# A change to a kernel

A Trainium2 kernel in Tile for eight cores. Each change is traced through the code before it is run; then its result is given, and at the end why.

## The inputs

From the reference program:

~~~python
D_MODEL = 1024
BATCH = 1
SEQ = 256
DEPTH = 1
CTX_LEN = 256
GRID_W = 64
F_GROUPS = 4
F_GROUP_DIM = 128
F_DIM = F_GROUPS * F_GROUP_DIM
NQK_HEADS = 4
NV_HEADS = 8
DK = 128
DV = 128
QK_DIM = NQK_HEADS * DK
V_DIM = NV_HEADS * DV
QKV_DIM = 2 * QK_DIM + V_DIM
CONV_K = 3
CHUNK = 64
BETA_OFF = QKV_DIM
A_OFF = BETA_OFF + 2 * NV_HEADS
GDN_IN_COLS = A_OFF + 2 * NV_HEADS
Z_OFF = GDN_IN_COLS
F_OFF = Z_OFF + V_DIM
GA_OFF = F_OFF + F_DIM
GB_OFF = GA_OFF + D_MODEL
IN_COLS = GB_OFF + D_MODEL
N_EXPERTS = 32
TOP_K = 4
D_EXPERT = D_MODEL
SWIGLU_ALPHA = 1.702
SWIGLU_LIMIT = 7.0
MOE_BLOCK = 128
EPS = 1e-6
kernel_name = 'hybrid_fnet_gdn_moe_dit_block'
_drawn_inputs = setup_float32
def setup_float32(seed: int = 0) -> dict:
    key = jax.random.key(0)
    ks = jax.random.split(key, 32)
    D = D_MODEL
    nrm = lambda k, shape, s: jax.random.normal(k, shape, jnp.float32) * s
    dt = jnp.exp(jax.random.uniform(ks[11], (DEPTH, 2, NV_HEADS), jnp.float32, math.log(1e-3), math.log(1e-1)))
    return {
        'x': nrm(ks[0], (BATCH, SEQ, D), 1.0),
        'c': nrm(ks[1], (BATCH, D), 1.0),
        'ctx': nrm(ks[2], (BATCH, CTX_LEN, D), 1.0),
        'c_ctx': nrm(ks[3], (D,), 1.0),
        'w_mod': nrm(ks[4], (DEPTH, D, 6 * D), 0.5 * D ** -0.5),
        'b_mod': nrm(ks[5], (DEPTH, 6 * D), 0.02),
        'norm1_g': 1.0 + nrm(ks[6], (DEPTH, D), 0.05),
        'norm2_g': 1.0 + nrm(ks[7], (DEPTH, D), 0.05),
        'w_in': nrm(ks[8], (DEPTH, D, IN_COLS), D ** -0.5),
        'conv_w': nrm(ks[9], (DEPTH, CONV_K, CONV_K, QKV_DIM), 1.0 / CONV_K),
        'a_log': jnp.log(jax.random.uniform(ks[10], (DEPTH, 2, NV_HEADS), jnp.float32, 1.0, 16.0)),
        'dt_bias': dt + jnp.log(-jnp.expm1(-dt)),
        'gdn_norm_g': 1.0 + nrm(ks[12], (DEPTH, DV), 0.05),
        'w_fourier_out': nrm(ks[13], (DEPTH, F_DIM, D), F_DIM ** -0.5),
        'w_gdn_out': nrm(ks[14], (DEPTH, V_DIM, D), V_DIM ** -0.5),
        'w_merge_out': nrm(ks[15], (DEPTH, D, D), D ** -0.5),
        'w_router': nrm(ks[16], (DEPTH, D, N_EXPERTS), D ** -0.5),
        'b_router': nrm(ks[17], (DEPTH, N_EXPERTS), 0.01),
        'w_gate': nrm(ks[18], (DEPTH, N_EXPERTS, D, D_EXPERT), D ** -0.5),
        'b_gate': nrm(ks[19], (DEPTH, N_EXPERTS, D_EXPERT), 0.01),
        'w_up': nrm(ks[20], (DEPTH, N_EXPERTS, D, D_EXPERT), D ** -0.5),
        'b_up': nrm(ks[21], (DEPTH, N_EXPERTS, D_EXPERT), 0.01),
        'w_down': nrm(ks[22], (DEPTH, N_EXPERTS, D_EXPERT, D), D_EXPERT ** -0.5),
        'b_down': nrm(ks[23], (DEPTH, N_EXPERTS, D), 0.01),
        'final_norm_g': 1.0 + nrm(ks[24], (D,), 0.05),
    }
def setup_float32(seed=0):
    import zlib
    import numpy as np
    out = dict(_drawn_inputs(seed))
    spreads = {}
    factors = {'ctx': 4.506,
     'c_ctx': 5.917,
     'norm1_g': 3.125,
     'gdn_norm_g': 6.589,
     'b_router': 40.194,
     'b_gate': 64.0,
     'b_up': 64.0,
     'b_down': 64.0,
     'norm2_g': 6.104}
    for name, (base, spread) in spreads.items():
        noise = np.random.default_rng([zlib.crc32(name.encode()), seed]).standard_normal(out[name].shape)
        drawn = base * np.exp(spread * noise) if base else spread * noise
        out[name] = __import__('jax').numpy.asarray(drawn.astype(out[name].dtype))
    for name, factor in factors.items():
        out[name] = (out[name] * factor).astype(out[name].dtype)
    return out
def setup_inputs():
    return {k: jnp.asarray(v).astype(jnp.bfloat16) for k, v in setup_float32(0).items()}
~~~

## The kernel

This version passes the check below. Parts that the changes do not touch are left out, as marked.

~~~python
import numpy as np
import ml_dtypes
import concourse.bass as bass
import concourse.tile as tile
from concourse import mybir
BF = mybir.dt.bfloat16
F32 = mybir.dt.float32
ACT = mybir.ActivationFunctionType
ALU = mybir.AluOpType
AX = mybir.AxisListType
GROUPS = [list(range(8))]
D = 1024
EPS = 1e-6
CAP = 96
NW = 9
BETA_OFF, A_OFF = 2048, 2064
Z_OFF = 2080
F_OFF = Z_OFF + 1024
GA_OFF = F_OFF + 512
GB_OFF = GA_OFF + 1024
def input_shard_spec():
    c = ("core_a", "core_b", "hbm")
    return {
        "w_gate": (None, c, None, None),
        "w_up": (None, c, None, None),
        "w_down": (None, c, None, None),
        "b_gate": (None, c, None),
        "b_up": (None, c, None),
        "b_down": (None, c, None),
    }
def _consts():
    i = np.arange(128)
    J, I = np.meshgrid(i, i, indexing="ij")
    parts = [np.eye(128), (J <= I), (J >= I), (J < I)]
    for s in range(7):
        b = 1 << s
        same = (J // (2 * b)) == (I // (2 * b))
        low = same & (J // b % 2 == 1) & (I // b % 2 == 0)
        parts.append(-1.0 * low)
        parts.append(-1.0 * low.T)
    a = np.concatenate([np.asarray(p, np.float32) for p in parts], axis=1)
    return a.astype(ml_dtypes.bfloat16)
# ... lines 43 to 55 left out
def kernel(tc, ins, outs):
    nc = tc.nc
    pid = nc.partition_id()
    PE, DVE, SC, GP = nc.tensor, nc.vector, nc.scalar, nc.gpsimd
# ... lines 60 to 64 left out
    NB = {"b": 6, "f": 2}
    def S(shape, dt=BF, name=None, tag=None):
        uid[0] += 1
        if tag is None:
            return sb.tile(shape, dt, name=name or f"t{uid[0]}")
        return sb.tile(shape, dt, tag=tag, bufs=1, name=name or f"t{uid[0]}")
    class View:
        def __init__(self, ap, flat=None):
            self.ap_ = ap
            self.flat = flat
        def __getitem__(self, k):
            return self.ap_[k]
    def composite(name, shapes, size=8192, tag="wexp", bufs=NW):
        t = sb.tile([128, size], BF, tag=tag, bufs=bufs, name=name)
        out, off = [], 0
        for sh in shapes:
            dt = BF
            if sh[-1] is F32:
                dt, sh = F32, sh[:-1]
            n = int(np.prod(sh)) * (2 if dt is F32 else 1)
            a = flat = t[:, off:off + n]
            if dt is F32:
                a = a.bitcast(F32)
            nm = "abcde"[:len(sh)]
            if len(sh) > 1:
                a = a.rearrange("p (%s) -> p %s" % (" ".join(nm), " ".join(nm)), **dict(zip(nm, sh)))
            out.append(View(a, flat))
            off += n
        assert off <= size, (name, off)
        return out
    def PS(dt=F32, tag="b"):
        uid[0] += 1
        return pp.tile([128, 512 if dt == F32 else 1024], dt, tag=tag, bufs=NB[tag], name=f"p{uid[0]}")
    def dma(out, in_):
        return nc.sync.dma_start(out=out, in_=in_)
    hold = []
    def mm(out, lhsT, rhs, start, stop):
        if hold:
            i_ = PE.matmul(out, lhsT=lhsT, rhs=rhs, start=start, stop=stop)
            j_ = hold.pop()
            if j_.ins.engine != i_.ins.engine:
                after(i_, j_)
            else:
                tc.add_manual_dep(i_.ins, j_.ins.name,
                                  mybir.DependencyInfo(mybir.DependencyClass.NoSync, mybir.DependencyReason.DATA), reason="order")
            return i_
        return PE.matmul(out, lhsT=lhsT, rhs=rhs, start=start, stop=stop)
    def act(out, in_, func, **kw):
        return SC.activation(out, in_, func, **kw)
    def sigm(t):
        act(t, t, ACT.Exp, scale=-1.0)
        act(t, t, ACT.Ln, bias=1.0)
        act(t, t, ACT.Exp, scale=-1.0)
    def gather(dst, src, pat="R p f -> S p R f"):
        with tc.collective(replica_groups=GROUPS, shared_outs=[dst[:]], sems=1) as cc:
            (recv,) = cc.sems
            tr = cc.remote_dma_broadcast_einops(dst[:], src[:], remote_sem=recv, repeat=pat)
            cc.wait_inc(recv, 16, acquire=[dst[:]])
        return tr
    def order_after(i, j):
        tc.add_manual_dep(i.ins, j.ins.name,
                          mybir.DependencyInfo(mybir.DependencyClass.NoSync, mybir.DependencyReason.DATA), reason="order")
    def after(i, j):
        tc.add_manual_dep(i.ins, j.ins.name,
                          mybir.DependencyInfo(mybir.DependencyClass.Sync, mybir.DependencyReason.DATA), reason="order")
    EI = mybir.EngineType
    ms = tc.manual_schedule(engines={EI.Activation})
    ms.__enter__()
    LE, SL = "natural_log_exp_and_others", "silu_and_others"
    fl = "p a b -> p (a b)"
# ... lines 135 to 147 left out
    rn0, kT, qT, kv, U, E2, kED, G = composite(
        "midF", [(256, F32), (512,), (256,), (2, 4, 128), (2, 4, 128), (2, 4, 128), (2, 2, 4, 128), (2, 256)],
        6912, "midF", 1)
    IAt, QK, qE = composite("bigG", [(7, 2, 512), (2, 2, 128), (2, 256)])
    kE, kD = View(kED[:, 0]), View(kED[:, 1])
    SC.dma_start(out=x_t[:], in_=ins["x"][0].rearrange("(a p) d -> p a d", p=128))
    SC.preload_act_table_set(LE)
    rowE = S([32, 128])
    dma(rowE[0:8, :], ins["c"][0].rearrange("(k p) -> k p", p=128))
    dma(rowE[8:16, :], ins["c_ctx"][:].rearrange("(k p) -> k p", p=128))
    dma(rowE[16:24, :], ins["norm1_g"][0].rearrange("(k p) -> k p", p=128))
    ident = S([128, 128], name="ident")
    cst = S([128, 17, 128], name="cst_sb")
    cdv = cst_d[:, :].rearrange("p (a b) -> p a b", b=128)
    dma(ident[:], cdv[:, 0, :])
    ident = ident[:]
    ustrict = cst[:, 2, :]
    wmod = ins["w_mod"][0].rearrange("(k p) n -> p k n", p=128)
# ... lines 166 to 170 left out
    def wcols(t, off, n=128):
        return dma(t[:], win[:, :, bass.ds(off, n)])
# ... lines 173 to 187 left out
    for t_ in (Xt, Yt):
        GP.tensor_copy(t_[:].rearrange("p d (u i) -> p (d u) i", u=4), ident.unsqueeze(1).to_broadcast([128, 8, 128]))
    epsc = S([128, 1], F32)
    DVE.memset(epsc[:], EPS)
    qbias = S([128, 1], F32)
    DVE.memset(qbias[:], float(np.log(128.0 ** -0.5)))
    ones_bf = S([128, 128])
    DVE.memset(ones_bf[:], 1.0)
    ones_f = S([128, 128], F32)
    DVE.memset(ones_f[:], 1.0)
    iota = S([128, CAP])
    GP.iota(iota[:], pattern=[[1, CAP]], base=0, channel_multiplier=0, allow_small_or_imprecise_dtypes=True)
    iow = S([128, 256])
    GP.iota(iow[:, 0:128], pattern=[[0, 2], [1, 64]], base=0, channel_multiplier=0, allow_small_or_imprecise_dtypes=True)
    GP.iota(iow[:, 128:256], pattern=[[0, 4], [1, 32]], base=64, channel_multiplier=0, allow_small_or_imprecise_dtypes=True)
    pve = PS(BF)
    PE.transpose(pve[:, 0:24], rowE[0:24, :], ident[0:24, 0:24])
    PE.transpose(pve[:, 32:34], rowB[:], ident[0:2, 0:2])
    vE = S([128, 40], F32)
    DVE.tensor_copy(vE[:, 0:24], pve[:, 0:24])
# ... lines 208 to 210 left out
    sgc = S([128, 16], F32)
    act(sgc[:], vE[:, 0:16], ACT.Exp, scale=-1.0)
    DVE.tensor_scalar(out=sgc[:], in0=sgc[:], scalar1=1.0, scalar2=None, op0=ALU.add)
    DVE.reciprocal(out=sgc[:], in_=sgc[:])
    DVE.tensor_tensor(out=sgc[:], in0=sgc[:], in1=vE[:, 0:16], op=ALU.mult)
    sc = S([128, 2, 2, 8])
    sgv = sgc[:].rearrange("p (a b) -> p a b", a=2)
    DVE.tensor_copy(sc[:, 0], sgv)
    DVE.tensor_tensor(out=sc[:, 1], in0=sgv, in1=sc[:, 0], op=ALU.subtract)
    scv = sc[:].rearrange("p h s k -> p (h s) k")
    pm = PS()
# ... lines 222 to 226 left out
    DVE.tensor_copy(mh[:], pm[:, 0:8].rearrange("p (a b) -> p a b", b=4))
    DVE.tensor_tensor(out=m1[:], in0=mh[:, :, 0:2], in1=mh[:, :, 2:4], op=ALU.add)
    m1_i = DVE.tensor_tensor(out=m1[:], in0=m1[:], in1=bm1[:].unsqueeze(2).to_broadcast([128, 2, 2]), op=ALU.add)
    m1a = S([128, 8, 4], F32)
    gather(m1a, View(m1[:].rearrange(fl)))
    wv_i = wcols(wv, pid * 128 + 1024)
    after(wv_i, m1_i)
# ... lines 234 to 237 left out
    dma(dd[:], dd_d[:, :])
    lt = S([128, 2, 2, 128])
    dma(lt[:], lt_d[bass.ds(pid % 2, 1)].rearrange("h (b p) c j -> p (h b) c j", p=128))
    wcols(wga, pid * 128 + GA_OFF)
    wcols(wgb, pid * 128 + GB_OFF)
    dma(wm2[:], wmod[:, :, bass.ds(pid * 512 + 2048, 512)])
    rowL = S([77, 128])
    dma(rowL[0:4, :], ins["b_mod"][0, bass.ds(pid * 512 + 2048, 512)].rearrange("(j p) -> j p", p=128))
    dma(rowL[4:12, :], ins["norm2_g"][0].rearrange("(k p) -> k p", p=128))
    dma(rowL[12:44, :], ins["b_gate"][0].rearrange("e (k p) -> (e k) p", p=128))
    dma(rowL[44:76, :], ins["b_up"][0].rearrange("e (k p) -> (e k) p", p=128))
    dma(rowL[76:77, :], ins["norm2_g"][0:1, bass.ds(pid * 128, 128)])
    gn_sb = S([128, 128])
    dma(gn_sb[:], ins["gdn_norm_g"][0].partition_broadcast(128))
    fgo = S([128, 128])
    dma(fgo[:], ins["final_norm_g"][bass.ds(pid * 128, 128)].partition_broadcast(128))
    wfo, wgo, wmo = composite("outw", [(4, 128), (8, 128), (8, 128)], 2560, "outw", 1)
    dma(wfo[:], ins["w_fourier_out"][0].rearrange("(k p) n -> p k n", p=128)[:, :, bass.ds(pid * 128, 128)])
    dma(wgo[:], ins["w_gdn_out"][0].rearrange("(k p) n -> p k n", p=128)[:, :, bass.ds(pid * 128, 128)])
    dma(wmo[:], ins["w_merge_out"][0].rearrange("(k p) n -> p k n", p=128)[:, :, bass.ds(pid * 128, 128)])
    xs = S([128, 2, 128])
    dma(xs[:], ins["x"][0].rearrange("(a p) d -> p a d", p=128)[:, :, bass.ds(pid * 128, 128)])
    wro = S([128, 32])
    dma(wro[:], ins["w_router"][0, bass.ds(pid * 128, 128), :])
    brb = S([128, 32])
    dma(brb[:], ins["b_router"][0].partition_broadcast(128))
    wtiles = {}
    wdma = []
    def wsrc(e, m):
        return ins[("w_gate", "w_up", "w_down")[m]][0, e].rearrange("(k p) n -> p k n", p=128)
    def wload(idx):
        e, m = divmod(idx, 3)
        t = sb.tile([128, 8, 1024], BF, tag="wexp", bufs=NW, name=f"wexp{idx}")
        src = wsrc(e, m)
        for h in range(8):
            i = nc.sync.dma_start(out=t[:, h, :], in_=src[:, h, :])
            wdma.append(i)
            lag = 4 if idx < 4 else 3 if idx < 9 else 8
            if len(wdma) > lag:
                after(i, wdma[-1 - lag])
        wtiles[idx] = t
    for idx in range(3):
        wload(idx)
    m1v = m1a[:].rearrange("p r (j s) -> p (r j) s", s=2)
    gsc = S([128, 8, 2], F32)
    with tc.high_priority():
        DVE.tensor_scalar(out=gsc[:], in0=m1v[:, 8:16, :], scalar1=1.0, scalar2=None, op0=ALU.add)
        DVE.tensor_tensor(out=gsc[:], in0=gsc[:], in1=g1v.unsqueeze(2).to_broadcast([128, 8, 2]), op=ALU.mult)
    cw = S([128, 32], F32)
    pcw = PS(BF)
    PE.transpose(pcw[:, 0:27], cwr[:], ident[0:27, 0:27])
    DVE.tensor_copy(cw[:, 0:27], pcw[:, 0:27])
    for t in (1, 2):
        for w in range(9):
            (DVE if t == 1 else GP).tensor_scalar(out=dg[:, 9 * t + w, :], in0=ident, scalar1=cw[:, 9 * t + w:9 * t + w + 1],
                                                      scalar2=None, op0=ALU.mult)
    ss = S([128, 4], F32)
    rs = S([128, 4], F32)
    for st in (1, 0):
        src = x_t if st else ctx_t
        act(junk[:], src[:, 0, :], ACT.Square, accum_out=ss[:, 2 * st:2 * st + 1])
        DVE.scalar_tensor_tensor(out=junk2[:], in0=src[:, 1, :], scalar=1.0, in1=src[:, 1, :], op0=ALU.mult,
                                 op1=ALU.mult, accum_out=ss[:, 2 * st + 1:2 * st + 2])
        act(rs[:, 2 * st:2 * st + 2], ss[:, 2 * st:2 * st + 2], ACT.Ln, scale=1.0 / D, bias=epsc[:])
        act(rs[:, 2 * st:2 * st + 2], rs[:, 2 * st:2 * st + 2], ACT.Exp, scale=-0.5)
        for b in range(2):
            DVE.tensor_scalar(out=dgl[:, 2 * st + b, :], in0=ident, scalar1=rs[:, 2 * st + b:2 * st + b + 1], scalar2=None,
                              op0=ALU.mult)
            if st:
                DVE.scalar_tensor_tensor(out=dgl[:, 4 + b, :], in0=ident, scalar=rs[:, 2 + b:3 + b], in1=dgl[:, 2 + b, :],
                                         op0=ALU.mult, op1=ALU.subtract)
    def warm(n):
        pw = PS(tag="f")
        hold.append(last)
        for _ in range(n):
            mm(pw[:], ident, x_t[:, 0, 0:512], True, True)
    for st in (1, 0):
        src = x_t if st else ctx_t
        for k2 in range(4):
            pt = PS()
            for kk in range(2):
                k = 2 * k2 + kk
                for b in range(2):
# ... lines 321 to 323 left out
                    if st:
                        mm(o, lh, dgl[:, 4 + b, :], False, True)
            if st == 0 and k2 == 1:
                warm(12)
            for kk in range(2):
# ... lines 329 to 332 left out
                if kk == 1:
                    act(o, i_, ACT.Identity, scale=s1, bias=s2)
                else:
                    DVE.tensor_scalar(out=o, in0=i_, scalar1=s1, scalar2=s2, op0=ALU.mult, op1=ALU.add)
    wab = S([128, 8, 4])
    for r in range(4):
# ... lines 339 to 346 left out
    def conv(t, wt, tag, dep=None):
# ... lines 348 to 357 left out
        for w in range(9):
            dr, dc = divmod(w, 3)
            mm(pv[:, 256:512], dg[:, 9 * t + w, :], px[:, t, dr:dr + 4, dc:dc + 64], w == 0, w == 8)
        if t != 0:
# ... lines 362 to 365 left out
    DVE.tensor_scalar(out=beta[:], in0=abs_[:, 0:2, :], scalar1=-40.0, scalar2=None, op0=ALU.max)
    pvk = conv(1, wk, "b")
    ksx = slx[:, 0, :]
    DVE.tensor_scalar(out=ksx, in0=pvk[:], scalar1=-40.0, scalar2=None, op0=ALU.max)
    al_own = S([128, 2], F32)
    dt_own = S([128, 2], F32)
    DVE.tensor_copy(al_own[:].unsqueeze(2), al_sb[:, :, bass.ds(pid, 1)])
    DVE.tensor_copy(dt_own[:].unsqueeze(2), dtb_sb[:, :, bass.ds(pid, 1)])
    nea = S([128, 2], F32)
    act(nea[:], al_own[:], ACT.Exp)
    ya_ = S([128, 2, 4], F32)
    DVE.tensor_tensor(out=ya_[:], in0=abs_[:, 2:4, :], in1=dt_own[:].unsqueeze(2).to_broadcast([128, 2, 4]), op=ALU.add)
    nab = S([128, 2, 4], F32)
    DVE.scalar_tensor_tensor(out=nab[:], in0=ya_[:], scalar=-1.0, in1=ya_[:], op0=ALU.mult, op1=ALU.min)
# ... lines 380 to 385 left out
    DVE.scalar_tensor_tensor(out=lg[:], in0=ya_[:], scalar=0.0, in1=nab[:], op0=ALU.max, op1=ALU.add)
    DVE.scalar_tensor_tensor(out=lg[:], in0=lg[:], scalar=-1.0, in1=nea[:].unsqueeze(2).to_broadcast([128, 2, 4]),
                             op0=ALU.mult, op1=ALU.mult)
    lgs = S([128, 2, 2, 4])
    DVE.tensor_copy(lgs[:, 0], lg[:])
    DVE.tensor_tensor(out=lgs[:, 1], in0=lg[:], in1=lgs[:, 0], op=ALU.subtract)
# ... lines 392 to 402 left out
    DVE.tensor_tensor(out=ekd[:].rearrange(fl), in0=gcs[:, 8:16], in1=gcs[:, 0:8], op=ALU.subtract)
# ... lines 404 to 419 left out
    DVE.tensor_tensor(out=sqk[:], in0=silu[1], in1=silu[1], op=ALU.mult)
# ... lines 421 to 428 left out
    DVE.tensor_scalar(out=sqs[:, 0:4], in0=pss[:, 0:4], scalar1=EPS, scalar2=None, op0=ALU.add)
    DVE.reciprocal(out=rk2[:], in_=sqs[:, 0:4])
    DVE.tensor_tensor(out=br2[:], in0=beta[:], in1=rk2[:].unsqueeze(1).to_broadcast([128, 2, 4]), op=ALU.mult)
# ... lines 432 to 453 left out
    def fill0():
        SC.copy(out=kv[:, 0].rearrange(fl), in_=ptk[:, 0:512])
        for d in range(2):
            GP.tensor_tensor(out=kE[:, d], in0=kv[:, 0], in1=eg[:, d, :].unsqueeze(2).to_broadcast([128, 4, 128]), op=ALU.mult)
        pvv = conv(2, wv, "f", silk_i)
        act(silu[2], pvv[:], ACT.Silu)
    def fill1():
        for w in range(9):
            q_ = DVE.tensor_scalar(out=dg[:, w, :], in0=ident, scalar1=cw[:, w:w + 1], scalar2=None, op0=ALU.mult)
            order_after(q_, U_i)
        pvq = conv(0, wq, "f")
        act(silu[0][:, 256:512], pvq[:, 256:512], ACT.Silu)
        DVE.tensor_tensor(out=sqq[:], in0=silu[0][:, 256:512], in1=silu[0][:, 256:512], op=ALU.mult)
        pt = PS(BF, tag="f")
        for b in range(4):
            PE.transpose(pt[:, 128 * b:128 * b + 128], silu[2][:, 128 * b:128 * b + 128], ident)
        DVE.tensor_copy(kv[:, 1].rearrange(fl), pt[:, 0:512])
    def fill2():
        pz = PS(tag="f")
        for b in range(2):
            for k in range(8):
                mm(pz[:, 128 * b:128 * b + 128], uT[:, k, 256 + 128 * b:384 + 128 * b], wz[:, k, :], k == 0, k == 7)
        act(zr[:], pz[:, 0:256].rearrange("p (b c) -> p b c", b=2), ACT.Silu)
        GP.tensor_tensor(out=zg[:], in0=zr[:], in1=gn_sb[:].unsqueeze(1).to_broadcast([128, 2, 128]), op=ALU.mult)
        for d in range(2):
            GP.tensor_tensor(out=qE[:, d, :], in0=silu[0][:, 256:512], in1=ebc[:, d, :], op=ALU.mult)
# ... lines 480 to 489 left out
        DVE.tensor_scalar(out=bu1[:].rearrange(fl), in0=vL[:, 44:76], scalar1=1.0, scalar2=None, op0=ALU.add)
# ... lines 491 to 496 left out
        DVE.tensor_tensor(out=m2[:], in0=mh2[:, :, 0], in1=mh2[:, :, 1], op=ALU.add)
        DVE.tensor_tensor(out=m2[:], in0=m2[:], in1=vL[:, 0:4], op=ALU.add)
# ... lines 499 to 504 left out
        DVE.tensor_scalar(out=sqs[:, 4:6], in0=psq[:, 0:2], scalar1=EPS, scalar2=None, op0=ALU.add)
# ... lines 506 to 510 left out
        DVE.tensor_tensor(out=ekd[:], in0=ekd[:], in1=rkb, op=ALU.mult)
        DVE.tensor_tensor(out=bro[:], in0=beta[:], in1=rkb, op=ALU.mult)
# ... lines 513 to 541 left out
    def half(ap, b, t):
        return ap.rearrange("p (n t b) -> p n t b", t=2, b=b)[:, :, t, :]
    for s in range(7):
        B = 1 << s
        M = [IAt[:, s, d_, :] for d_ in range(2)]
# ... lines 547 to 556 left out
        for d_ in range(2):
# ... lines 558 to 562 left out
            if s < 6:
                pX[d_] = PS()
                mm(pX[d_][:, 0:256], ident, half(Xt[:, d_, :], B, d_), True, False)
                for u in range(4):
                    us = slice(128 * u, 128 * u + 128)
                    mm(pX[d_][:, 64 * u:64 * u + 64], Yt[:, d_, us], half(M[d_][:, us], B, d_), False, u == 3)
        for d_ in range(2):
            if s < 6:
                o = half(Xt[:, d_, :], B, d_)
                i_ = pX[d_][:, 0:256].rearrange("p (n b) -> p n b", b=B)
                DVE.tensor_copy(o, i_) if d_ else SC.copy(out=o, in_=i_)
            o = half(Yt[:, d_, :], B, 1 - d_)
            i_ = pY[d_][:, 0:256].rearrange("p (n b) -> p n b", b=B)
            SC.copy(out=o, in_=i_) if d_ else DVE.tensor_copy(o, i_)
        if s < len(fills):
            with tc.high_priority(offset=-200):
# ... lines 579 to 584 left out
    with tc.high_priority(offset=-600):
        pya = PS(tag="f")
        for g in range(4):
            mm(pya[:, 0:256], wfo[:, g, :], ffa[:, 2 * g:2 * g + 2, :].rearrange(fl), g == 0, g == 3)
        DVE.tensor_tensor(out=gya[:], in0=gab[:, 0, :], in1=pya[:, 0:256], op=ALU.mult)
    for d_ in range(2):
        for h in range(2):
# ... lines 592 to 597 left out
            for bb in range(2):
                b = 2 * h + bb
                if bb == 0:
                    act(uw[:, d_, b, :], pu[:, 0:256], ACT.Copy, scale=bro[:, d_, b:b + 1])
                else:
                    DVE.tensor_scalar(out=uw[:, d_, b, :], in0=pu[:, 256:512], scalar1=bro[:, d_, b:b + 1],
                                      scalar2=None, op0=ALU.mult)
    order = ((0, 1, 2, 3), (1, 0, 3, 2))
    AT = {}
    for i_ in (1, 2):
        for d_ in range(2):
            b = order[d_][i_]
            pa = PS()
            mm(pa[:, 0:128], uw[:, d_, b, 128:256], kD[:, d_, b, :], True, True)
            at = View(ATt[:, 2 * (i_ - 1) + d_, :])
            DVE.scalar_tensor_tensor(out=at[:], in0=ident, scalar=egt[:, d_, b:b + 1], in1=pa[:, 0:128],
                                     op0=ALU.mult, op1=ALU.subtract)
            AT[d_, b] = at
    Sst = {}
    for step in range(3):
        for d_ in range(2):
            b = order[d_][step]
            ps_ = PS()
            if step > 0:
                mm(ps_[:, 0:128], AT[d_, b][:], Sst[d_, step][:], True, False)
            mm(ps_[:, 0:128], kD[:, d_, b, :], uw[:, d_, b, 0:128], step == 0, True)
            s_ = View(Stt[:, 2 * step + d_, :])
            if d_ == 0:
                SC.copy(out=s_[:], in_=ps_[:, 0:128])
            else:
                DVE.tensor_copy(s_[:], ps_[:, 0:128])
            Sst[d_, step + 1] = s_
    for d_ in range(2):
        pgm = PS()
        for b in range(2):
            mm(pgm[:, 128 * b:128 * b + 128], uw[:, d_, 2 + b, 128:256], QK[:, d_, b, :], True, True)
        DVE.tensor_tensor(out=G[:, d_, :], in0=qE[:, d_, :], in1=pgm[:, 0:256], op=ALU.subtract)
    po = PS()
    for b in range(2):
        o_ = po[:, 128 * b:128 * b + 128]
        st_f, st_b = (2, 3) if b == 0 else (3, 2)
        mm(o_, QK[:, 0, b, :], uw[:, 0, 2 + b, 0:128], True, False)
        mm(o_, QK[:, 1, b, :], uw[:, 1, 2 + b, 0:128], False, False)
        mm(o_, G[:, 0, 128 * b:128 * b + 128], Sst[0, st_f][:], False, False)
        mm(o_, G[:, 1, 128 * b:128 * b + 128], Sst[1, st_b][:], False, True)
    so = S([128, 2], F32)
    oj = S([128, 256], tag="h1")
    for b in range(2):
        act(oj[:, 128 * b:128 * b + 128], po[:, 128 * b:128 * b + 128], ACT.Square, scale=rr[:, 4 + b:5 + b],
            accum_out=so[:, b:b + 1])
    ro = S([128, 2], F32)
    act(ro[:], so[:], ACT.Ln, scale=1.0 / 128, bias=epsc[:])
    act(ro[:], ro[:], ACT.Exp, scale=-0.5)
    DVE.tensor_tensor(out=ro[:], in0=ro[:], in1=rr[:, 4:6], op=ALU.mult)
    for b in range(2):
        DVE.scalar_tensor_tensor(out=yh[:, b, :], in0=po[:, 128 * b:128 * b + 128], scalar=ro[:, b:b + 1],
                                 in1=zg[:, b, :], op0=ALU.mult, op1=ALU.mult)
    pty = PS(BF)
    for b in range(2):
        PE.transpose(pty[:, 128 * b:128 * b + 128], yh[:, b, :], ident)
    yT = S([128, 256], tag="h2")
    DVE.tensor_copy(yT[:], pty[:, 0:256])
    yTa = S([128, 8, 256], name="yTa", tag="r0")
    gather(yTa, yT)
    m2g = m2a[:].rearrange("p r j -> p (r j)").rearrange("p (t k) -> p t k", t=4)
    own = S([128, 4], F32)
    DVE.tensor_copy(own[:].unsqueeze(2), m2g[:, :, bass.ds(pid, 1)])
    gs2 = S([128, 8], F32)
    DVE.tensor_scalar(out=gs2[:], in0=m2g[:, 2, :], scalar1=1.0, scalar2=None, op0=ALU.add)
    DVE.tensor_tensor(out=gs2[:], in0=gs2[:], in1=g2v, op=ALU.mult)
    sh2 = m2g[:, 1, :]
    gs2o = S([128, 1], F32)
    DVE.scalar_tensor_tensor(out=gs2o[:], in0=own[:, 2:3], scalar=1.0, in1=g2o, op0=ALU.add, op1=ALU.mult)
    wrf = S([128, 32], F32)
    DVE.tensor_copy(wrf[:], wro[:])
    plb = PS(tag="f")
    mm(plb[:, 0:32], own[:, 1:2].to_broadcast([128, 128]), wrf[:], True, True)
    msg = S([128, 98], F32)
    DVE.tensor_copy(msg[:, 66:98], plb[:, 0:32])
    wrs = S([128, 32], F32)
    DVE.tensor_scalar(out=wrs[:], in0=wrf[:], scalar1=gs2o[:], scalar2=None, op0=ALU.mult)
    dgg = S([128, 128], F32)
    DVE.tensor_scalar(out=dgg[:], in0=ident, scalar1=own[:, 3:4], scalar2=None, op0=ALU.mult)
    pgb = PS(tag="f")
    mm(pgb[:, 0:128], ones_f[:], dgg[:], True, True)
    g2b = S([128, 128], F32)
    DVE.tensor_copy(g2b[:], pgb[:, 0:128])
    pxs = PS(BF, tag="f")
    for b in range(2):
        PE.transpose(pxs[:, 128 * b:128 * b + 128], xs[:, b, :], ident)
    xTo = S([128, 256])
    DVE.tensor_copy(xTo[:], pxs[:, 0:256])
    pyb = PS()
    for h in range(8):
        mm(pyb[:, 0:256], wgo[:, h, :], yTa[:, h, :], h == 0, h == 7)
    mT = S([128, 256], tag="h2")
    tmp = S([128, 256], F32, tag="f1")
    DVE.tensor_tensor(out=tmp[:], in0=gab[:, 1, :], in1=pyb[:, 0:256], op=ALU.mult)
    DVE.tensor_tensor(out=mT[:], in0=tmp[:], in1=gya[:], op=ALU.add)
    mTa = S([128, 8, 256], name="mTa", tag="r1")
    gather(mTa, mT)
    pmg = PS()
    for k in range(8):
        mm(pmg[:, 0:256], wmo[:, k, :], mTa[:, k, :], k == 0, k == 7)
    x1f = S([128, 256], F32, tag="f2")
    DVE.scalar_tensor_tensor(out=x1f[:], in0=pmg[:, 0:256], scalar=own[:, 0:1], in1=xTo[:], op0=ALU.mult, op1=ALU.add)
    x1q = S([128, 256], F32, tag="f1")
    act(x1q[:], x1f[:], ACT.Square)
    plg = PS()
    for b in range(2):
        mm(plg[:, 40 * b:40 * b + 32], x1f[:, 128 * b:128 * b + 128], wrs[:], True, True)
        mm(plg[:, 40 * b + 32:40 * b + 33], x1q[:, 128 * b:128 * b + 128], ones_f[:, 0:1], True, True)
    DVE.tensor_copy(msg[:, 0:66].rearrange("p (a b) -> p a b", a=2),
                    plg[:, 0:80].rearrange("p (a b) -> p a b", a=2)[:, :, 0:33])
    x1T = S([128, 256], tag="h2")
    SC.copy(out=x1T[:], in_=x1f[:])
    px1 = PS(BF)
    for b in range(2):
        PE.transpose(px1[:, 128 * b:128 * b + 128], x1T[:, 128 * b:128 * b + 128], ident)
    x1o = S([128, 256])
    DVE.tensor_copy(x1o[:], px1[:, 0:256])
    lga, xe, Sr, Srx, Swx = composite("lateE", [(8, 98, F32), (2, 8, 2, CAP), (2, 4, CAP), (2, CAP), (2, 256)], 6400, "midE", 1)
    SwT, gate, up, sg, at_, bd, atx = composite(
        "lateF", [(4, 2, 256)] + [(8, CAP)] * 4 + [(1024,), (8, CAP)], 6912, "midF", 1)
    (Sw,) = composite("lateW", [(2, 4, 256)], 2560, "outw", 1)
    dma(bd[0:4, :], ins["b_down"][0])
    x1a = S([128, 8, 256], name="x1a", tag="r0")
    with tc.collective(replica_groups=GROUPS, shared_outs=[lga[:], x1a[:]], sems=2) as cc:
        s1_, s2_ = cc.sems
        cc.remote_dma_broadcast_einops(lga[:], msg[:], remote_sem=s1_, repeat="R p f -> S p R f")
        cc.remote_dma_broadcast_einops(x1a[:], x1o[:], remote_sem=s2_, repeat="R p f -> S p R f")
        cc.wait_inc(s1_, 16, acquire=[lga[:]])
        cc.wait_inc(s2_, 16, acquire=[x1a[:]])
    x1v = x1a[:].rearrange("p k (b d) -> p k b d", b=2)
    lsum = S([128, 98], F32)
    DVE.tensor_reduce(out=lsum[:], in_=lga[:].rearrange("p r c -> p c r"), axis=AX.X, op=ALU.add)
    lbias = S([128, 32], F32)
    DVE.tensor_tensor(out=lbias[:], in0=lsum[:, 66:98], in1=brb[:], op=ALU.add)
    lsv = lsum[:, 0:66].rearrange("p (a b) -> p a b", a=2)
    r2 = S([128, 2], F32)
    act(r2[:], lsv[:, :, 32], ACT.Ln, scale=1.0 / D, bias=epsc[:])
    act(r2[:], r2[:], ACT.Exp, scale=-0.5)
    lgt = S([128, 2, 32], F32)
    lgo = S([128, 2, 4], F32)
    top = S([128, 2, 8], F32)
    ntop = S([128, 2], F32)
    den = S([128, 2], F32)
    exo = S([128, 2, 4], F32)
    exj = S([128, 2, 4], F32)
    msk = S([128, 2, 4], F32)
    mskb = S([128, 2, 4])
    wgt = S([128, 2, 4], F32)
    wgs = S([128, 2, 4], F32)
    mr = S([128, 2, 4], F32)
    for b in range(2):
        DVE.scalar_tensor_tensor(out=lgt[:, b, :], in0=lsv[:, b, 0:32], scalar=r2[:, b:b + 1], in1=lbias[:],
                                 op0=ALU.mult, op1=ALU.add)
        DVE.max(out=top[:, b, :], in_=lgt[:, b, :])
    DVE.tensor_copy(lgo[:], lgt[:, :, bass.ds(pid * 4, 4)])
    DVE.tensor_scalar(out=ntop[:], in0=top[:, :, 0], scalar1=-1.0, scalar2=None, op0=ALU.mult)
    for b in range(2):
        DVE.tensor_scalar(out=msk[:, b, :], in0=lgo[:, b, :], scalar1=top[:, b, 3:4], scalar2=None, op0=ALU.is_ge)
        act(exj[:, b, :], top[:, b, 0:4], ACT.Exp, bias=ntop[:, b:b + 1], accum_out=den[:, b:b + 1])
        act(exo[:, b, :], lgo[:, b, :], ACT.Exp, bias=ntop[:, b:b + 1])
    DVE.tensor_copy(mskb[:], msk[:])
    DVE.tensor_tensor(out=mr[:], in0=msk[:], in1=r2[:].unsqueeze(2).to_broadcast([128, 2, 4]), op=ALU.mult)
    SC.preload_act_table_set(SL)
    ppos = PS()
    mm(ppos[:, 0:4], ustrict, mskb[:, 0, :], True, True)
    mm(ppos[:, 4:8], ustrict, mskb[:, 1, :], True, False)
    mm(ppos[:, 4:8], ones_bf[:], mskb[:, 0, :], False, True)
    mm(ppos[:, 8:12], ones_bf[:], mskb[:, 0, :], True, False)
    mm(ppos[:, 8:12], ones_bf[:], mskb[:, 1, :], False, True)
    pos = S([128, 8], F32)
    DVE.tensor_copy(pos[:], ppos[:, 0:8])
    for e in range(4):
        for b in range(2):
            DVE.tensor_scalar(out=Sr[:, b, e, :], in0=iota[:, 0:CAP], scalar1=pos[:, 4 * b + e:4 * b + e + 1],
                              scalar2=mr[:, b, e:e + 1], op0=ALU.is_equal, op1=ALU.mult)
    cnt = S([1, 5], mybir.dt.int32)
    cntf = S([1, 5], F32)
    DVE.tensor_copy(cntf[:, 0:4], ppos[0:1, 8:12])
    DVE.tensor_reduce(out=cntf[:, 4:5], in_=cntf[:, 0:4], axis=AX.X, op=ALU.max)
    DVE.tensor_copy(cnt[:], cntf[:])
    DVE.reciprocal(out=den[:], in_=den[:])
    for b in range(2):
        DVE.scalar_tensor_tensor(out=wgt[:, b, :], in0=exo[:, b, :], scalar=den[:, b:b + 1], in1=msk[:, b, :],
                                 op0=ALU.mult, op1=ALU.mult)
    DVE.tensor_scalar(out=wgs[:], in0=wgt[:], scalar1=1.0 / 1.702, scalar2=None, op0=ALU.mult)
    def modulated(o, i_, k, on_act):
        if on_act:
            act(o, i_, ACT.Identity, scale=gs2[:, k:k + 1], bias=sh2[:, k:k + 1])
        else:
            DVE.tensor_scalar(out=o, in0=i_, scalar1=gs2[:, k:k + 1], scalar2=sh2[:, k:k + 1], op0=ALU.mult, op1=ALU.add)
    n2 = 2 * CAP
    for ep in range(2):
        for kq in range(4):
            px_ = PS()
            for kk in range(2):
                for b in range(2):
                    mm(px_[:, n2 * kk:n2 * kk + n2], x1v[:, 2 * kq + kk, b, :], Sr[:, b, 2 * ep:2 * ep + 2].rearrange(fl),
                       b == 0, b == 1)
            for kk in range(2):
                modulated(xe[:, ep, 2 * kq + kk].rearrange(fl), px_[:, n2 * kk:n2 * kk + n2], 2 * kq + kk, kk % 2 == 1)
    for e in range(4):
        for b in range(2):
            DVE.tensor_scalar(out=Sw[:, b, e], in0=iow[:], scalar1=pos[:, 4 * b + e:4 * b + e + 1], scalar2=wgs[:, b, e:e + 1],
                              op0=ALU.is_equal, op1=ALU.mult)
    yes_ = S([128, 2, 2, 512], name="yes", tag="r1")
    def gate_up(e, xin, w2, at_):
        for m_ in range(2):
            dst, bia, lim = ((gate, bgf, 7.0), (up, bu1, 8.0))[m_]
            for hh in range(2):
                pg2 = PS(tag="bf"[m_])
                for h4 in range(4):
                    hc = 4 * hh + h4
                    for k in range(8):
                        mm(pg2[:, CAP * h4:CAP * h4 + CAP], w2[m_][:, k, 128 * hc:128 * hc + 128], xin(k), k == 0, k == 7)
                for h4 in range(4):
                    hc = 4 * hh + h4
                    DVE.tensor_scalar(out=dst[:, hc, :], in0=pg2[:, CAP * h4:CAP * h4 + CAP],
                                      scalar1=bia[:, e, hc:hc + 1], scalar2=lim, op0=ALU.add, op1=ALU.min)
                hs = slice(4 * hh, 4 * hh + 4)
                if m_ == 0:
                    act(sg[:, hs, :], gate[:, hs, :], ACT.Silu, scale=1.702)
                else:
                    DVE.scalar_tensor_tensor(out=at_[:, hs, :], in0=up[:, hs, :], scalar=-6.0, in1=sg[:, hs, :],
                                             op0=ALU.max, op1=ALU.mult)
    def down(w_, ye, at_):
        py = [PS(), PS()]
        for hc in range(8):
            for h in range(2):
                PE.matmul(py[0][64 * h:64 * h + 64, :], lhsT=at_[:, hc, 0:64], rhs=w_[:, hc, 512 * h:512 * h + 512],
                          start=hc == 0, stop=hc == 7, tile_position=(0, 64 * h))
        SC.copy(out=ye[:, 0, :], in_=py[0][:])
        for hp in range(4):
            for h in range(2):
                for o in range(2):
                    q = 32 * (2 * h + o)
                    PE.matmul(py[1][q:q + 32, :], lhsT=at_[:, 2 * hp + o, 64:CAP], rhs=w_[:, 2 * hp + o, 512 * h:512 * h + 512],
                              start=hp == 0, stop=hp == 3, tile_position=(0, q))
        DVE.tensor_copy(ye[:, 1, :], py[1][:])
    def combine(swt, ye, stop):
        for b in range(2):
            for v in range(2):
                for h in range(2):
                    r = slice(64 * h, 64 * h + 64)
                    PE.matmul(pout[2 * b + h][:], lhsT=swt(r, v, b), rhs=ye[r, v, :], start=False, stop=stop and v == 1,
                              tile_position=(64 * h, 0))
    def swap(dst, src):
        pst = PS(BF, tag="f")
        for v in range(2):
            for b in range(2):
                PE.transpose(pst[:, 256 * v + 128 * b:256 * v + 128 * b + 128], src[:, b, 128 * v:128 * v + 128], ident)
        return DVE.tensor_copy(dst, pst[:, 0:512])
    def extra(e, p, wx):
        ye = yes_[:, 1]
        flat = xe[:, 0].rearrange("p k a c -> p (k a c)")
        xex = flat[:, 0:8 * CAP].rearrange("p (k c) -> p k c", k=8)
        swx = flat[:, 8 * CAP:8 * CAP + 512]
        for b in range(2):
            q = posx[:, b:b + 1]
            DVE.tensor_scalar(out=q, in0=pos[:, 4 * b + e:4 * b + e + 1], scalar1=float(-CAP * p), scalar2=None, op0=ALU.add)
            DVE.tensor_scalar(out=Srx[:, b], in0=iota[:], scalar1=q, scalar2=mr[:, b, e:e + 1],
                              op0=ALU.is_equal, op1=ALU.mult)
            DVE.tensor_scalar(out=Swx[:, b], in0=iow[:], scalar1=q, scalar2=wgs[:, b, e:e + 1],
                              op0=ALU.is_equal, op1=ALU.mult)
        for kq in range(2):
            px_ = PS(tag="f")
            for kk in range(4):
                k = 4 * kq + kk
                for b in range(2):
                    mm(px_[:, CAP * kk:CAP * kk + CAP], x1v[:, k, b, :], Srx[:, b], b == 0, b == 1)
            for kk in range(4):
                k = 4 * kq + kk
                modulated(xex[:, k, :], px_[:, CAP * kk:CAP * kk + CAP], k, k % 2 == 1)
        swap(swx, Swx)
        gate_up(e, lambda k: xex[:, k, :], wx, atx)
        down(wx[2], ye, atx)
        combine(lambda r, v, b: swx[r, 256 * v + 128 * b:256 * v + 128 * b + 128], ye, False)
    posx = S([128, 2], F32)
    def overflow():
        cnts = [nc.values_load(cnt[0:1, e_:e_ + 1], min_val=0, max_val=256) for e_ in range(4)]
        wx = [sb.tile([128, 8, 1024], BF, tag="wexp", bufs=NW, name=f"wx{m_}") for m_ in range(3)]
        for e in range(4):
            with tc.If(cnts[e] > CAP):
                for m_ in range(3):
                    GP.dma_start(out=wx[m_][:], in_=wsrc(e, m_))
                extra(e, 1, wx)
                p = 2
                while CAP * p < 256:
                    with tc.If(cnts[e] > CAP * p):
                        extra(e, p, wx)
                    p += 1
    ats = [atx, at_]
    def gu(e):
        gate_up(e, lambda k: xe[:, e // 2, k, e % 2, :], [wtiles[3 * e], wtiles[3 * e + 1]], ats[e % 2])
    def dc(e):
        ye = yes_[:, e % 2]
        down(wtiles[3 * e + 2], ye, ats[e % 2])
        combine(lambda r, v, b: SwT[r, e, v, 128 * b:128 * b + 128], ye, e == 3)
    gu(0)
    wload(9)
    wload(10)
    wgb_ = S([128, 2, 4])
    DVE.tensor_copy(wgb_[:], wgt[:])
    pwt = PS(BF, tag="f")
    for b in range(2):
        PE.transpose(pwt[0:4, 128 * b:128 * b + 128], wgb_[:, b, :], ident)
    wtT = S([4, 256])
    DVE.tensor_copy(wtT[:], pwt[0:4, 0:256])
    swap(SwT[:, 0].rearrange(fl), Sw[:, :, 0])
    pout = [PS() for _ in range(4)]
    for e in range(1, 4):
        gu(e)
        i_ = swap(SwT[:, e].rearrange(fl), Sw[:, :, e])
        if e == 1:
            for b in range(2):
                for h in range(2):
                    mm(pout[2 * b + h][:], wtT[:, 128 * b:128 * b + 128], bd[0:4, 512 * h:512 * h + 512], True, False)
        dc(e - 1)
        if e == 1:
# ... lines 920 to 925 left out
        if e == 1:
            for j_ in li:
                if j_.ins.engine == EI.PE:
                    hold.append(j_)
    send = View(sb.tile([128, 8192], BF, tag="wexp", bufs=NW, name="send")[:, 0:2048].rearrange(
        "p (s b d) -> p s b d", s=8, b=2))
    GP.memset(send[:, 0, 0, 0:2], 0.0)
    def last_():
        dc(3)
        for h in range(2):
            for b in range(2):
                o = send[:, 4 * h:4 * h + 4, b, :]
                i_ = pout[2 * b + h][:].rearrange("p (s d) -> p s d", s=4)
                if b == 0:
                    DVE.tensor_copy(o, i_)
                else:
                    SC.copy(out=o, in_=i_)
    with tc.If(cmx > CAP, preferred_fallthrough_block=False) as cmp_:
        overflow()
        last_()
    with cmp_.Else():
        last_()
    SC.preload_act_table_set(LE)
    rv = S([128, 8, 256], name="rv", tag="r1")
    with tc.collective(replica_groups=GROUPS, shared_outs=[rv[:]], sems=1) as cc:
        (recv,) = cc.sems
        cc.remote_dma_broadcast_einops(rv[:], send[:].rearrange("p s b d -> p s (b d)"), remote_sem=recv,
                                       rearrange="R p S f -> S p R f")
        cc.wait_inc(recv, 16, acquire=[rv[:]])
    pfin = PS()
    for r in range(8):
        mm(pfin[:, 0:256], ident, rv[:, r, :], r == 0, r == 7)
    x2f = S([128, 2, 128], F32, tag="f2")
    DVE.tensor_tensor(out=x2f[:], in0=pfin[:, 0:256].rearrange("p (b d) -> p b d", b=2),
                      in1=g2b[:].unsqueeze(1).to_broadcast([128, 2, 128]), op=ALU.mult)
    DVE.tensor_tensor(out=x2f[:], in0=x2f[:], in1=x1o[:].rearrange("p (b d) -> p b d", b=2), op=ALU.add)
    x2 = S([128, 260])
    s3p = S([128, 2], F32)
    oj2 = S([128, 256], tag="h1")
    for b in range(2):
        act(oj2[:, 128 * b:128 * b + 128], x2f[:, b, :], ACT.Square, accum_out=s3p[:, b:b + 1])
    DVE.tensor_tensor(out=x2[:, 0:256].rearrange("p (b d) -> p b d", b=2), in0=x2f[:],
                      in1=fgo[:].unsqueeze(1).to_broadcast([128, 2, 128]), op=ALU.mult)
    DVE.tensor_copy(x2[:, 256:258], s3p[:])
    DVE.tensor_tensor(out=x2[:, 258:260], in0=s3p[:], in1=x2[:, 256:258], op=ALU.subtract)
    x2a = S([128, 8, 260], name="x2a", tag="r0")
    gather(x2a, x2)
    x2v = x2a[:, :, 0:256].rearrange("p k (b d) -> p b k d", b=2)
    s3 = S([128, 2], F32)
    DVE.tensor_reduce(out=s3[:], in_=x2a[:, :, 256:260].rearrange("p r (h c) -> p c h r", h=2), axis=AX.XY, op=ALU.add)
    r3 = S([128, 2], F32)
    act(r3[:], s3[:], ACT.Ln, scale=1.0 / D, bias=epsc[:])
    act(r3[:], r3[:], ACT.Exp, scale=-0.5)
    ot = S([128, 2, 8, 128], name="ot", tag="r1")
    od = outs[0][0].rearrange("(a p) d -> p a d", p=128)
    act(ot[:, 0], x2v[:, 0], ACT.Copy, scale=r3[:, 0:1])
    DVE.tensor_scalar(out=ot[:, 1], in0=x2v[:, 1], scalar1=r3[:, 1:2], scalar2=None, op0=ALU.mult)
    for b in (1, 0):
        nc.sync.dma_start(out=od[:, b, :], in_=ot[:, b].rearrange("p k d -> p (k d)"))
    ms.__exit__(None, None, None)
    psp.__exit__(None, None, None)
    sbp.__exit__(None, None, None)
~~~

## The check

Each version is built for the chip and then run in the instruction-level simulator with its race detector on. The run must end, and the outputs must be finite and agree with the reference within bounds. A version can fail by a data race, a semaphore race, a deadlock, NaN or inf, wrong values, a read of memory that it has not written, or a refusal by the build. The simulator fills memory that was never written with NaN and refuses most reads of bytes that still belong to an earlier tile. Tile gives a tile its slot at its first write; tiles of one tag take their slots in the order in which the code first writes them, while other ready work may be reordered; a deadlock over slots is found when the kernel is built.

## Change 1, to the kernel above

~~~diff
--- before.py
+++ after.py
@@ -259,6 +259,8 @@
     dma(xs[:], ins["x"][0].rearrange("(a p) d -> p a d", p=128)[:, :, bass.ds(pid * 128, 128)])
     wro = S([128, 32])
     dma(wro[:], ins["w_router"][0, bass.ds(pid * 128, 128), :])
+    wra = S([128, 8, 32])
+    dma(wra[:], ins["w_router"][0].rearrange("(k p) e -> p k e", p=128))
     brb = S([128, 32])
     dma(brb[:], ins["b_router"][0].partition_broadcast(128))
     wtiles = {}
@@ -670,18 +672,18 @@
     DVE.scalar_tensor_tensor(out=gs2o[:], in0=own[:, 2:3], scalar=1.0, in1=g2o, op0=ALU.add, op1=ALU.mult)
     wrf = S([128, 32], F32)
     DVE.tensor_copy(wrf[:], wro[:])
+    shl = S([128, 2, 8])
+    DVE.tensor_copy(shl[:, 0], sh2)
+    DVE.tensor_tensor(out=shl[:, 1], in0=sh2, in1=shl[:, 0], op=ALU.subtract)
     plb = PS(tag="f")
-    mm(plb[:, 0:32], own[:, 1:2].to_broadcast([128, 128]), wrf[:], True, True)
-    msg = S([128, 98], F32)
-    DVE.tensor_copy(msg[:, 66:98], plb[:, 0:32])
+    for k in range(8):
+        for h in range(2):
+            mm(plb[:, 0:32], shl[:, h, k:k + 1].to_broadcast([128, 128]), wra[:, k, :], k + h == 0, k + h == 8)
+    msg = S([128, 66], F32)
+    lbias = S([128, 32], F32)
+    DVE.tensor_tensor(out=lbias[:], in0=plb[:, 0:32], in1=brb[:], op=ALU.add)
     wrs = S([128, 32], F32)
     DVE.tensor_scalar(out=wrs[:], in0=wrf[:], scalar1=gs2o[:], scalar2=None, op0=ALU.mult)
-    dgg = S([128, 128], F32)
-    DVE.tensor_scalar(out=dgg[:], in0=ident, scalar1=own[:, 3:4], scalar2=None, op0=ALU.mult)
-    pgb = PS(tag="f")
-    mm(pgb[:, 0:128], ones_f[:], dgg[:], True, True)
-    g2b = S([128, 128], F32)
-    DVE.tensor_copy(g2b[:], pgb[:, 0:128])
     pxs = PS(BF, tag="f")
     for b in range(2):
         PE.transpose(pxs[:, 128 * b:128 * b + 128], xs[:, b, :], ident)
@@ -707,7 +709,7 @@
     for b in range(2):
         mm(plg[:, 40 * b:40 * b + 32], x1f[:, 128 * b:128 * b + 128], wrs[:], True, True)
         mm(plg[:, 40 * b + 32:40 * b + 33], x1q[:, 128 * b:128 * b + 128], ones_f[:, 0:1], True, True)
-    DVE.tensor_copy(msg[:, 0:66].rearrange("p (a b) -> p a b", a=2),
+    DVE.tensor_copy(msg[:].rearrange("p (a b) -> p a b", a=2),
                     plg[:, 0:80].rearrange("p (a b) -> p a b", a=2)[:, :, 0:33])
     x1T = S([128, 256], tag="h2")
     SC.copy(out=x1T[:], in_=x1f[:])
@@ -716,10 +718,10 @@
         PE.transpose(px1[:, 128 * b:128 * b + 128], x1T[:, 128 * b:128 * b + 128], ident)
     x1o = S([128, 256])
     DVE.tensor_copy(x1o[:], px1[:, 0:256])
-    lga, xe, Sr, Srx, Swx = composite("lateE", [(8, 98, F32), (2, 8, 2, CAP), (2, 4, CAP), (2, CAP), (2, 256)], 6400, "midE", 1)
+    lga, xe, Sr, Srx, Swx = composite("lateE", [(8, 66, F32), (2, 8, 2, CAP), (2, 4, CAP), (2, CAP), (2, 256)], 6400, "midE", 1)
     SwT, gate, up, sg, at_, bd, atx = composite(
         "lateF", [(4, 2, 256)] + [(8, CAP)] * 4 + [(1024,), (8, CAP)], 6912, "midF", 1)
-    (Sw,) = composite("lateW", [(2, 4, 256)], 2560, "outw", 1)
+    Sw, g2t = composite("lateW", [(2, 4, 256), (512,)], 2560, "outw", 1)
     dma(bd[0:4, :], ins["b_down"][0])
     x1a = S([128, 8, 256], name="x1a", tag="r0")
     with tc.collective(replica_groups=GROUPS, shared_outs=[lga[:], x1a[:]], sems=2) as cc:
@@ -729,11 +731,21 @@
         cc.wait_inc(s1_, 16, acquire=[lga[:]])
         cc.wait_inc(s2_, 16, acquire=[x1a[:]])
     x1v = x1a[:].rearrange("p k (b d) -> p k b d", b=2)
-    lsum = S([128, 98], F32)
+    dgg = View(mTa[:].rearrange(fl)[:, 0:1024].rearrange("p (k c) -> p k c", k=8))
+    pgb = PS()
+    for k in range(8):
+        DVE.tensor_scalar(out=dgg[:, k], in0=ident, scalar1=m2g[:, 3, k:k + 1], scalar2=None, op0=ALU.mult)
+        h, q = divmod(k, 4)
+        PE.matmul(pgb[64 * h:64 * h + 64, 128 * q:128 * q + 128], lhsT=ones_bf[:, 0:64], rhs=dgg[:, k], start=True, stop=True,
+                  tile_position=(0, 64 * h))
+    DVE.tensor_copy(g2t[:], pgb[:])
+    pgd = [PS(), PS()]
+    for h in range(2):
+        PE.matmul(pgd[h][0:4, :], lhsT=ident[:, 64 * h:64 * h + 1].to_broadcast([128, 4]), rhs=g2t[:], start=True, stop=True)
+        DVE.tensor_tensor(out=bd[0:4, 512 * h:512 * h + 512], in0=bd[0:4, 512 * h:512 * h + 512], in1=pgd[h][0:4, :], op=ALU.mult)
+    lsum = S([128, 66], F32)
     DVE.tensor_reduce(out=lsum[:], in_=lga[:].rearrange("p r c -> p c r"), axis=AX.X, op=ALU.add)
-    lbias = S([128, 32], F32)
-    DVE.tensor_tensor(out=lbias[:], in0=lsum[:, 66:98], in1=brb[:], op=ALU.add)
-    lsv = lsum[:, 0:66].rearrange("p (a b) -> p a b", a=2)
+    lsv = lsum[:].rearrange("p (a b) -> p a b", a=2)
     r2 = S([128, 2], F32)
     act(r2[:], lsv[:, :, 32], ACT.Ln, scale=1.0 / D, bias=epsc[:])
     act(r2[:], r2[:], ACT.Exp, scale=-0.5)
@@ -829,14 +841,14 @@
             for h in range(2):
                 PE.matmul(py[0][64 * h:64 * h + 64, :], lhsT=at_[:, hc, 0:64], rhs=w_[:, hc, 512 * h:512 * h + 512],
                           start=hc == 0, stop=hc == 7, tile_position=(0, 64 * h))
-        SC.copy(out=ye[:, 0, :], in_=py[0][:])
+        DVE.tensor_tensor(out=ye[:, 0, :], in0=py[0][:], in1=g2t[:], op=ALU.mult)
         for hp in range(4):
             for h in range(2):
                 for o in range(2):
                     q = 32 * (2 * h + o)
                     PE.matmul(py[1][q:q + 32, :], lhsT=at_[:, 2 * hp + o, 64:CAP], rhs=w_[:, 2 * hp + o, 512 * h:512 * h + 512],
                               start=hp == 0, stop=hp == 3, tile_position=(0, q))
-        DVE.tensor_copy(ye[:, 1, :], py[1][:])
+        DVE.tensor_tensor(out=ye[:, 1, :], in0=py[1][:], in1=g2t[:], op=ALU.mult)
     def combine(swt, ye, stop):
         for b in range(2):
             for v in range(2):
@@ -954,34 +966,30 @@
         cc.wait_inc(recv, 16, acquire=[rv[:]])
     pfin = PS()
     for r in range(8):
-        mm(pfin[:, 0:256], ident, rv[:, r, :], r == 0, r == 7)
-    x2f = S([128, 2, 128], F32, tag="f2")
-    DVE.tensor_tensor(out=x2f[:], in0=pfin[:, 0:256].rearrange("p (b d) -> p b d", b=2),
-                      in1=g2b[:].unsqueeze(1).to_broadcast([128, 2, 128]), op=ALU.mult)
-    DVE.tensor_tensor(out=x2f[:], in0=x2f[:], in1=x1o[:].rearrange("p (b d) -> p b d", b=2), op=ALU.add)
+        mm(pfin[:, 0:256], ident, rv[:, r, :], r == 0, False)
+    mm(pfin[:, 0:256], ident, x1o[:], False, True)
     x2 = S([128, 260])
-    s3p = S([128, 2], F32)
+    s3p = x2[:, 256:260].bitcast(F32)
     oj2 = S([128, 256], tag="h1")
     for b in range(2):
-        act(oj2[:, 128 * b:128 * b + 128], x2f[:, b, :], ACT.Square, accum_out=s3p[:, b:b + 1])
-    DVE.tensor_tensor(out=x2[:, 0:256].rearrange("p (b d) -> p b d", b=2), in0=x2f[:],
+        act(oj2[:, 128 * b:128 * b + 128], pfin[:, 128 * b:128 * b + 128], ACT.Square, accum_out=s3p[:, b:b + 1])
+    DVE.tensor_tensor(out=x2[:, 0:256].rearrange("p (b d) -> p b d", b=2), in0=pfin[:, 0:256].rearrange("p (b d) -> p b d", b=2),
                       in1=fgo[:].unsqueeze(1).to_broadcast([128, 2, 128]), op=ALU.mult)
-    DVE.tensor_copy(x2[:, 256:258], s3p[:])
-    DVE.tensor_tensor(out=x2[:, 258:260], in0=s3p[:], in1=x2[:, 256:258], op=ALU.subtract)
     x2a = S([128, 8, 260], name="x2a", tag="r0")
     gather(x2a, x2)
     x2v = x2a[:, :, 0:256].rearrange("p k (b d) -> p b k d", b=2)
     s3 = S([128, 2], F32)
-    DVE.tensor_reduce(out=s3[:], in_=x2a[:, :, 256:260].rearrange("p r (h c) -> p c h r", h=2), axis=AX.XY, op=ALU.add)
+    DVE.tensor_reduce(out=s3[:], in_=x2a[:, :, 256:260].bitcast(F32).rearrange("p r c -> p c r"), axis=AX.X, op=ALU.add)
     r3 = S([128, 2], F32)
     act(r3[:], s3[:], ACT.Ln, scale=1.0 / D, bias=epsc[:])
     act(r3[:], r3[:], ACT.Exp, scale=-0.5)
     ot = S([128, 2, 8, 128], name="ot", tag="r1")
     od = outs[0][0].rearrange("(a p) d -> p a d", p=128)
-    act(ot[:, 0], x2v[:, 0], ACT.Copy, scale=r3[:, 0:1])
     DVE.tensor_scalar(out=ot[:, 1], in0=x2v[:, 1], scalar1=r3[:, 1:2], scalar2=None, op0=ALU.mult)
-    for b in (1, 0):
-        nc.sync.dma_start(out=od[:, b, :], in_=ot[:, b].rearrange("p k d -> p (k d)"))
+    nc.sync.dma_start(out=od[:, 1, :], in_=ot[:, 1].rearrange("p k d -> p (k d)"))
+    act(ot[:, 0, 0:4], x2v[:, 0, 0:4], ACT.Copy, scale=r3[:, 0:1])
+    DVE.tensor_scalar(out=ot[:, 0, 4:8], in0=x2v[:, 0, 4:8], scalar1=r3[:, 0:1], scalar2=None, op0=ALU.mult)
+    nc.sync.dma_start(out=od[:, 0, :], in_=ot[:, 0].rearrange("p k d -> p (k d)"))
     ms.__exit__(None, None, None)
     psp.__exit__(None, None, None)
     sbp.__exit__(None, None, None)
~~~

### Trace

1. Diff in order.
 - `wra` [128,8,32] BF, a new untagged tile filled by DMA on sync.
 - Router bias: `shl` [128,2,8], 16 matmuls into `plb` (tag f), `msg` cut to 66 columns, `lbias` moved earlier, F32 `dgg`/`pgb`/`g2b` removed.
 - `msg[:]` write; `lga` (8,66,F32); `lateW` gains `g2t` (512).
 - After the collective: `dgg` as a view of `mTa` (tag r1), `pgb` and two `pgd` (tag b), `g2t` written, `bd` scaled in place, `lsum` 66 wide.
 - `down`: one SC copy and one DVE copy become DVE multiplies by `g2t`.
 - Tail: `x1o` enters `pfin` by matmul, `x2f` is removed, `s3p` becomes an F32 view of `x2`, `s3` reads it back, the output is split.

2. Does the bias group open and close once? `start` is `k + h == 0`, so only (0,0). A middle trip, k=3 h=1, gives 4: neither flag. `stop` is `k + h == 8`, so only (7,1). The group is alone in its tile over columns 0:32. The first matmul overwrites and the other 15 add.

3. Are the values those of the old sum? `m2g` has flat index 8t+k and t=1 is `sh2`, as `modulated` uses it, so feature 128k+p sits at [p,k]. `wra` is loaded with `(k p) e -> p k e`, the same feature order. Formerly each core computed its own 128 features and the eight were summed through columns 66:98 of `lga`. Now every core sums all 1024 features itself. The pair `shl[:,0]`, `shl[:,1]` is the high part and the remainder; both are written by DVE before the matmuls. Both matmul operands are BF. `lbias` adds `brb` once, before its reader `lgt`. Equal sum.

4. Composite sizes. `lateE`: 8·66·2=1056, plus 3072, 768, 192, 512, is 5600, under 6400. `lateW`: 2048+512=2560, exactly the assert's limit `off <= size`. The F32 view begins at offset 0. SBUF growth is small: `wra` is 512 bytes per partition, while F32 `dgg` and `g2b` of 512 bytes each go. No space concern.

5. Does `msg` match its message? The write reshapes 66 as 2×33, from `plg` columns 0:33 and 40:73. `lsv` uses the same 2×33 form, and column 32 is the square sum. Every element of `msg` is written, and the broadcast shapes are [128,66] into [128,8,66].

6. Is `mTa` free to be overwritten by `dgg`? Peers fill it in `gather(mTa, mT)`, whose `cc.wait_inc(recv, 16, acquire=[dst[:]])` precedes its readers. The last old reader is the `pmg` loop, k=7. The DVE writes to columns 0:1024 come later in code on the same tile, so Tile orders them behind the PE reads of those columns. The next r1 tile, `yes_`, is first written in `down(0)`. Before that, `pgb` reads the view and is copied to `g2t`, and `down` reads `g2t`. No cycle and no unordered remote write.

7. `pgb` by hand. k=0: h=0,q=0, partitions 0–63, columns 0:128. k=3: columns 384:512. k=4: h=1,q=0, partitions 64–127. k=7: the last quarter. `ones_bf[:, 0:64]` gives M=64, which agrees with column tile 64h. Does `start=True` at q=1 damage q=0? The Trainium skill's PSUM page says such a matmul clears bits, not data, over bank and quadrants; nothing accumulates afterwards. All 128×512 words are written before the copy.

8. Does `g2t` meet the layout of `ye`? `g2t[64h+i,d]` is gate 512h+d. `py[0]` rows 64h hold output columns 512h onward. `py[1]` rows q=32(2h+o) are 0,32 for h=0 and 64,96 for h=1. Both halves agree. Each multiply has one PSUM input and one SBUF input, so the skill's one-PSUM-input limit on VectorE holds.

9. `bd`. The lhsT `ident[:, 64h]` broadcast to four columns picks row 64h of `g2t`, so `pgd[h][0:4]` is gates 512h..512h+511. `bd` was filled by `dma(bd[0:4, :], ...)` on the same tile, so the DVE multiply waits for it, and the `pout` matmul comes after. Its slot (midF) is freed by earlier GDN work, so the DVE wait has no path back to itself. Expert output and bias are both gated now, each once.

10. PSUM slots. `pgb`, `pgd[0]`, `pgd[1]` take b slots after `px1` and each is emptied by a DVE read before `ppos` and the `px_` sequence need turnover. Later b use is four `pout` plus two `py`, six of six, as `NB` allows. Tag f loses one user.

11. Removed waits. The deleted `SC.copy` in `down` was one read of `py[0]`; the DVE multiply is now its reader and the producer of `ye[:, 0, :]`, which `combine` reads. The `tc.If` arms use the same function. Nothing waited on the copy alone.

12. The tail: is the gate dropped or doubled? `x2f` was `pfin*g2b + x1o`; now `rv` is already gated and `x1o` joins with `start=False, stop=True`, after r=7 with `False`. `x1o` is token-major [128,256], like `rv[:, r, :]`, so the identity keeps it. `x1o` is untagged and still whole. ACT and DVE both read `pfin`'s bank; Tile serializes same-bank pairs of engines.

13. `s3p`: byte offset 512 in `x2`, a multiple of 4, two F32 words in four BF elements. Two `accum_out` writes fill both, and DVE fills 0:256, so the gather reads only written bytes. On receipt, row stride 260 BF is 130 F32, and the bitcast slice [128,8,2] reduces over r to [128,2]. The stored bytes are the F32 sums, unsplit.

14. Can the raw halves be taken for numbers? The gather carries `x2` as BF, so the low half of an F32 sum may look like a BF NaN pattern. The transfer is a copy without cast, and only the F32 view does arithmetic on those columns; `x2v` stops at 256. Whether a finiteness test looks at DMA words by dtype is not settled by any printed line. A residual risk, not a fault.

15. Output: `ot[:,1]` is whole before its DMA; `ot[:,0,0:4]` by ACT and `4:8` by DVE cover eight blocks with the same `r3[:, 0:1]`. Both stores depend on their writers.

16. Weighing: no step ended in a fault. BF rounding of the gate is about one part in 2^9, like the kernel's other roundings. The riskiest access is the F32 view inside `x2`; the F32 bitcast in the `s3` reduction closes it for values. The overwrite of `mTa` is closed by the `pmg` reads and Tile's tile ordering. The forecast is a pass.

Verdict before the run: it passes the check (chance of passing: 80 in 100).

### Result

The version produced NaN or inf.

~~~text
concourse.bass_interp.WorkerFailure: Worker process crashed during simulation: 1 (exit code 1), 2 (exit code 1), 4 (exit code 1), 5 (exit code 1), 6 (exit code 1), 7 (exit code 1), 8 (exit code 1)
Worker 1 raised bass_rust.NonfiniteError: t328_4318 has 1 nan elements, 0.0030048076923076925%
(The other workers' errors are in this exception's `raised`, and on stderr.)
~~~

## Trying a fix

Step 14 named it as a risk. One element at 0.0030048% means 33280, or 128·260: `t328_4318` is `x2`. Worker 1 met a low half of an F32 `s3p` sum that reads as BF NaN in `gather(x2a, x2)`. The gather must see F32 words, as `lga`'s does in its BF tile.

~~~diff
--- before.py
+++ after.py
@@ -977,5 +977,5 @@
                       in1=fgo[:].unsqueeze(1).to_broadcast([128, 2, 128]), op=ALU.mult)
     x2a = S([128, 8, 260], name="x2a", tag="r0")
-    gather(x2a, x2)
+    gather(View(x2a[:].bitcast(F32)), View(x2[:].bitcast(F32)))
     x2v = x2a[:, :, 0:256].rearrange("p k (b d) -> p b k d", b=2)
     s3 = S([128, 2], F32)
~~~

As F32, each row is 130 words: two are real sums, and each other word has a finite BF value as its high half, so its exponent is finite. The 260 BF elements make 130 words and the bytes moved are unchanged. The new risks are bitcast views in the collective, a form that `lga` already uses as destination, and a value fault hidden behind the stop; both look small. Chance of passing: 88 in 100.

The patched version passed the check.

The run confirms that the check is content once the collective takes both tiles through F32 views; it was not run on a chip. The patch only quiets the check: the same bytes move and the same sums are read. It gives up nothing of the change. "The gather must see F32 words" is too strong: the kernel before the change passed with two BF values per sum. No other printed place needs mending.

## Why change 1 failed

The finiteness test takes elements in the type of the access, not in that of the tile: the patched version still declares `x2` in BF. Before the change each sum travelled as two genuine BF values, rounded part and remainder. A raw low half is a BF NaN when its eight exponent bits are all ones and its seven mantissa bits are not all zero, about 1 in 256.

Only the checker objects: on a chip these bytes do no harm, since the gather copies without a cast and only F32 arithmetic reads those bytes.

The trace in hindsight. Step 14 found the place and let it go. It wrote that "the low half of an F32 sum may look like a BF NaN pattern", then closed with "A residual risk, not a fault", although it had left open whether the finiteness test looks at transferred words by dtype. It never counted. With 128·2 = 256 low halves per core at about 1 in 256, about one is expected per core, and one somewhere on eight cores was nearly certain. The open question alone stood between pass and failure.

The removed lines pointed there too: `DVE.tensor_copy(x2[:, 256:258], s3p[:])` and the subtract after it. Step 13 was right about alignment, written bytes and values, but did not ask what those bytes are in the type by which the gather takes them. `lga` was a useful contrast: its F32 sums also lie in a BF tile, but its collective takes them through an F32 view. Step 16 then called the F32 view closed "for values" and forecast a pass.

Step 10 also undercounts: `PS(tag="bf"[m_])` makes the gate half of `gate_up` use tag b as well, so the later b use is more than `pout` and `py`. The patched version has the same use and passes.

To carry over. When a change stores F32 bits through a bitcast inside a BF tile that is then sent or read whole, check the type of each access and count how many low halves can form a BF NaN, because this simulator tests elements in the type of the access.
